# A change to a kernel

A Trainium2 kernel in Tile. Each change is traced through the code before it is run; then its result is given, and at the end why.

## The inputs

From the reference program:

~~~python
D_MODEL = 1024
BATCH = 1
SEQ = 256
DEPTH = 2
CHUNK = 64
Q_BLOCK = 128
NORM_EPS = 1e-6
MLA_HEADS = 8
MLA_Q_LORA = 512
MLA_KV_LORA = 256
MLA_NOPE = 128
MLA_ROPE = 64
MLA_V = 128
MLA_WIDTH = MLA_HEADS * MLA_V
ROPE_BASE = 10000.0
RWKV_HEAD = 64
RWKV_HEADS = D_MODEL // RWKV_HEAD
RWKV_WIDTH = RWKV_HEADS * RWKV_HEAD
RWKV_DECAY_LORA = 64
RWKV_AAA_LORA = 64
RWKV_SHIFT_COLS = 3 * RWKV_WIDTH + RWKV_DECAY_LORA + RWKV_AAA_LORA
RWKV_GN_EPS = 64e-5
GLA_HEADS = 4
GLA_KEY_WIDTH = D_MODEL // 2
GLA_WIDTH = D_MODEL
GLA_DK = GLA_KEY_WIDTH // GLA_HEADS
GLA_DV = GLA_WIDTH // GLA_HEADS
GLA_GATE_LORA = 16
GLA_GATE_NORM = 16.0
IN_SIZES = (
    MLA_Q_LORA, MLA_KV_LORA, MLA_ROPE, MLA_WIDTH,
    RWKV_SHIFT_COLS, RWKV_WIDTH,
    GLA_KEY_WIDTH, GLA_KEY_WIDTH, GLA_WIDTH, GLA_GATE_LORA, GLA_WIDTH,
    D_MODEL, D_MODEL, D_MODEL,
)
N_IN = sum(IN_SIZES)
kernel_name = "hybrid_mla_rwkv7_gla_stream_block"
_first_inputs = setup_inputs
~~~

The reference program's inputs, by name, type and shape:

~~~text
x: float32 [1, 256, 1024]
c: float32 [1, 1024]
positions: int32 [1, 256]
ada_w: float32 [2, 1024, 3072]
ada_b: float32 [2, 3072]
norm_pre: float32 [2, 1024]
norm_post: float32 [2, 1024]
w_in: float32 [2, 1024, 12240]
rwkv_mu: float32 [2, 3200]
mla_q_norm: float32 [2, 512]
mla_kv_norm: float32 [2, 256]
mla_w_uq: float32 [2, 512, 1536]
mla_w_ukv: float32 [2, 256, 2048]
mla_w_o: float32 [2, 1024, 1024]
rwkv_w0: float32 [2, 1024]
rwkv_w2: float32 [2, 64, 1024]
rwkv_a0: float32 [2, 1024]
rwkv_a2: float32 [2, 64, 1024]
rwkv_k_k: float32 [2, 1024]
rwkv_k_a: float32 [2, 1024]
rwkv_r_k: float32 [2, 16, 64]
rwkv_ln_w: float32 [2, 1024]
rwkv_ln_b: float32 [2, 1024]
rwkv_w_o: float32 [2, 1024, 1024]
gla_w2: float32 [2, 16, 512]
gla_b: float32 [2, 512]
gla_norm: float32 [2, 256]
gla_w_o: float32 [2, 1024, 1024]
w_out: float32 [2, 1024, 1024]
~~~

## The kernel

This version passes the check below. Parts that the changes do not touch are left out, as marked.

~~~python
import math
from contextlib import ExitStack
import numpy as np
import concourse.bass as bass
import concourse.tile as tile
from concourse import mybir
from concourse._compat import with_exitstack
F32 = mybir.dt.float32
BF16 = mybir.dt.bfloat16
F32R = mybir.dt.float32r
I32 = mybir.dt.int32
AF = mybir.ActivationFunctionType
ALU = mybir.AluOpType
AX = mybir.AxisListType
PSUM = bass.MemoryType.PSUM
DRAM = bass.MemoryType.DRAM
P = 128
T = 256
D = 1024
KD = 8
# ... lines 21 to 25 left out
GLA_SCALE = 128 ** -0.5
# ... lines 27 to 33 left out
S_GQ, S_GK, S_GV, S_GZ, S_GATE_C = 7, 9, 11, 15, 19
S_CQ, S_CKV, S_MZ, S_GATE_A, S_RZ, S_GATE_B = 29, 31, 32, 36, 40, 44
# ... lines 36 to 77 left out
):
    nc = tc.nc
    V, A, G, PE = nc.vector, nc.scalar, nc.gpsimd, nc.tensor
    const = ctx.enter_context(tc.tile_pool(name="const", bufs=1))
    wts = ctx.enter_context(tc.tile_pool(name="wts", bufs=2))
    lay = ctx.enter_context(tc.tile_pool(name="lay", bufs=1))
    skew = lay.tile([P, 48], F32, name="skew")
    dram = ctx.enter_context(tc.tile_pool(name="dram", bufs=2, space=DRAM))
    ps_d = ctx.enter_context(tc.tile_pool(name="ps_d", bufs=3, space=PSUM))
    ps_c = ctx.enter_context(tc.tile_pool(name="ps_c", bufs=2, space=PSUM))
    ps_m = ctx.enter_context(tc.tile_pool(name="ps_m", bufs=3, space=PSUM))
# ... lines 89 to 104 left out
    ident = cut(P)
    gmask = cut(128)
    amask = cut(P)
    halfsel = cut(2)
    sgn = cut(1)
    one_b = cut(1)
    ifreq = cut(1)
    eps6 = cut(1)
    gneps = cut(1)
# ... lines 114 to 116 left out
    def sums(ps, src, sel):
        for half in range(2):
            PE.matmul(ps[:, half], src[:, half * P:(half + 1) * P], sel, start=True, stop=True)
    def to_rows(pool, src, n, nm):
        hl = pool.tile([P, 2, 2, n], F32R, tag=f"hl{n}", name=f"hl{nm}", bufs=2)
        V.tensor_copy(hl[:, :, 0], src)
        V.tensor_sub(hl[:, :, 1], src, hl[:, :, 0].bitcast(F32))
        ps = ps_m.tile([2 * n, T], F32, tag="m", name=f"ptr{nm}")
        for half in range(2):
            PE.matmul(
                ps[:, half * P:(half + 1) * P], hl[:, half].rearrange("p a b -> p (a b)").bitcast(F32), ident,
                start=True, stop=True)
        rows = pool.tile([2 * n, T], F32R, tag=f"rows{n}", name=f"rows{nm}", bufs=2)
        A.copy(rows, ps)
        return rows
    def spread(ps, rows, j, sel):
        PE.matmul(ps, sel[:, j:j + 1].broadcast_to([sel.shape[0], P]), rows, start=True, stop=True)
    def spread2(ps, rows, j):
        PE.matmul(ps, pick8[:, j:j + 2].rearrange("p a b -> p (a b)"), rows, start=True, stop=True)
    G.memset(skew, 0.0)
    cosT = const.tile([P, T], F32, name="cosT")
    sinT = const.tile([P, T], F32, name="sinT")
    def rope_tables():
        with tc.tile_pool(name="rope", bufs=1, reuse_waits="tile") as rp:
# ... lines 141 to 181 left out
        L = Layer()
        L.par = const.tile([P, NPAR], F32, tag="par", name=f"par{l}", bufs=2)
        nc.sync.dma_start(L.par, par[l])
        L.mod = const.tile([P, 24], F32, tag="mod", name=f"mod{l}", bufs=2)
        L.der = const.tile([P, 25 + 8 + 8 + 8], F32, tag="der", name=f"der{l}", bufs=2)
        L.s1 = const.tile([P, 8], F32, tag="s1", name=f"s1_{l}", bufs=2)
        L.gcol = const.tile([P, 8], F32, tag="gcol", name=f"gcol{l}", bufs=2)
        L.p = lambda n, i=0, w=1: L.par[:, POFF[n] + i:POFF[n] + i + w]
        return L
    def derive(L):
        mu0 = POFF["mu_l"]
        G.tensor_scalar(L.der[:, 0:25], L.par[:, mu0:mu0 + 25], -1.0, 1.0, ALU.mult, ALU.add)
        G.tensor_scalar(L.der[:, 25:41], L.par[:, POFF["w0"]:POFF["w0"] + 16], 0.5, None, ALU.mult)
        G.tensor_scalar(L.der[:, 41:49], L.p("k_a", 0, 8), -1.0, 1.0, ALU.mult, ALU.add)
        L.omm = lambda n, i: L.der[:, POFF[n] - mu0 + i:POFF[n] - mu0 + i + 1]
# ... lines 197 to 202 stand in the diff
    since = [0]
    def interleave():
        since[0] += 1
        if pending and since[0] >= pending[0][0]:
            since[0] = 0
            pending.pop(0)[1]()
    def ada_part(L, l, slots, pool=None):
        for s in slots:
            for i in range(2):
                if pool is None:
# ... lines 213 to 220 left out
    def start(L, hl, firsts, order):
# ... lines 222 to 226 left out
        ss = ps_m.tile([P, 2, KD], F32, tag="m", name="ss0")
        for s in range(4):
            sq = pp.tile([P, 2, T], F32, tag="sq", name="sq0", bufs=2)
            A.activation(sq, xn[:, 2 * s:2 * s + 2], AF.Square)
            for i in range(2):
                sums(ss[:, :, 2 * s + i:2 * s + i + 1], sq[:, i], one_b)
        ri = rms_row(pp, ss, 1.0 / D, "0")
        for s in range(4):
            x2 = xn[:, 2 * s:2 * s + 2]
            V.tensor_mul(x2, x2, ri.unsqueeze(1).broadcast_to([P, 2, T]))
        slots, ks, left = [], [], {}
        def mm(w, ps, k):
            left[id(ps)] -= 1
# ... lines 240 to 246 stand in the diff
            if what == "a":
                k = len(ks)
                ada_part(L, 0, (k,), pp)
                ada_in(L, k, k + 1)
                hT = pp.tile([P, T], F32, tag="hT0", name="hT0", bufs=3)
                A.activation(hT, xn[:, k], AF.Identity, scale=L.s1[:, k:k + 1], bias=L.mod[:, k:k + 1])
                split(hhi[:, k], hlo[:, k], hT)
                ks.append(k)
                for w, ps in slots:
                    mm(w, ps, k)
            else:
                n, src, pool, tag = firsts[len(slots)]
# ... lines 259 to 269 left out
    def ada_in(L, k0=0, k1=8):
# ... lines 271 to 277 left out
    def weights(src, name, n=2048, pool=None, sub=None):
        out = []
        for c in range(0, n, CHUNK):
# ... lines 281 to 286 left out
            nc.sync.dma_start(wr, src[:, c:c + CHUNK])
            A.copy(hi, wr)
            (sub or V).tensor_sub(lo, wr, hi.bitcast(F32))
            out.append((hi, lo))
        return out
    def dense(ps, w, kt, i, act):
        ah, al = act
        at = i * kt * P
        hi, lo = w[at // CHUNK]
# ... lines 296 to 309 stand in the diff
    early, early_v = {}, {}
    def dense_pair(src, name, act, **how):
        if name in early:
            return early.pop(name)
        w = weights(src, name, **how)
        ps = ps_d.tile([P, 2, T], F32, tag="d", name=f"ps_{name}")
# ... lines 316 to 318 left out
    def split(hi, lo, src, scale=None):
        if scale is None:
            A.copy(hi, src)
# ... lines 322 to 325 left out
    def rms_row(pool, ss, inv, nm):
        r = pool.tile([P, 2, 1], F32, tag="rr", name=f"rr{nm}", bufs=2)
        V.tensor_reduce(r[:, :, 0], ss, AX.X, ALU.add)
        A.activation(r, r, AF.Sqrt, scale=inv, bias=eps6)
        V.reciprocal(r, r)
        rows = to_rows(pool, r, 1, nm)
        ps = ps_m.tile([P, T], F32, tag="m", name=f"ri{nm}")
# ... lines 333 to 352 left out
    def prenorm(L, hl, pp, xr, i):
# ... lines 354 to 357 left out
        for half in range(2):
# ... lines 359 to 362 left out
            for pr in range(2):
                for k in (2 * pr, 2 * pr + 1):
                    kk = half * 4 + k
# ... lines 366 to 369 left out
                ks = slice(half * 4 + 2 * pr, half * 4 + 2 * pr + 2)
                rows = slice(i * P, (i + 1) * P)
                split(hhi[:, ks, rows], hlo[:, ks, rows], hT[:, 2 * pr:2 * pr + 2])
    def shifted(L, dst, ps, name, i):
        A.activation(dst, ps, AF.Identity, scale=L.omm(name, i))
        V.scalar_tensor_tensor(dst[:, 1:T], ps[:, 0:T - 1], L.p(name, i), dst[:, 1:T], ALU.mult, ALU.add)
    def rw_prep(L, l, qp, h, sh):
        R = Layer()
        R.vs = rw.tile([P, 4, T], F32, tag="vs", name=f"vs{l}{qp}", bufs=2)
        R.AR = rw.tile([P, 4, 8, 2, 32], F32, tag="AR", name=f"AR{l}{qp}")
        R.BK = rw.tile([P, 4, 8, 2, 32], F32, tag="BK", name=f"BK{l}{qp}")
        R.GC = rw.tile([P, 4, 8], F32, tag="GC", name=f"GC{l}{qp}")
# ... lines 382 to 388 stand in the diff
            ks = rp.tile([P, 4, T], F32, name="ks")
            k2 = rp.tile([P, 4, T], F32, name="k2")
            rs = rp.tile([P, 4, T], F32, name="rs")
            G.memset(E1[:, :, :, 0:1], 1.0)
            for s in range(2):
                g2 = slice(2 * s, 2 * s + 2)
                pw = ps_m.tile([P, 2, T], F32, tag="m", name="pw")
                pa = ps_m.tile([P, 2, T], F32, tag="m", name="pa")
                tw = rp.tile([P, 2, T], F32, tag="t2", name="tw", bufs=3)
                ta = rp.tile([P, 2, T], F32, tag="t2", name="ta", bufs=3)
                for i in range(2):
                    c = slice((2 * s + i) * P, (2 * s + i + 1) * P)
                    PE.matmul(pw[:, i], lora[0:64, c], sh[0:64, :], start=True, stop=True)
                    PE.matmul(pa[:, i], lora[64:128, c], sh[64:128, :], start=True, stop=True)
                for i in range(2):
                    A.activation(tw[:, i], pw[:, i], AF.Tanh, scale=0.5, bias=L.hw0(qp * 4 + 2 * s + i))
                for i in range(2):
                    A.activation(ta[:, i], pa[:, i], AF.Tanh, scale=0.5, bias=L.ha0(qp * 4 + 2 * s + i))
                G.tensor_scalar(tw, tw, -0.5 * DECAY, -0.5 * DECAY, ALU.mult, ALU.add)
                cum = rp.tile([P, 2, T], F32, tag="t2", name="cum", bufs=3)
                for i in range(2):
                    V.tensor_tensor_scan(cum[:, i], m32, tw[:, i], 0.0, ALU.mult, ALU.add)
                A.activation(
                    E1[:, g2, :, 1:33].rearrange("p g c t -> p (g c) t"),
                    cum.rearrange("p g (c t) -> p (g c) t", t=32), AF.Exp)
                A.activation(E2[:, g2], cum, AF.Exp, scale=-1.0)
# ... lines 415 to 423 stand in the diff
                    g = 2 * s + i
                    j = qp * 4 + g
# ... lines 426 to 450 stand in the diff
                V.tensor_mul(k2[:, g2], k2[:, g2], bc)
                G.tensor_mul(av[:, g2], av[:, g2], k2[:, g2])
                def v3(ap):
                    return ap.rearrange("p g (c t) -> p (g c) t", t=32)
                e1 = E1[:, g2].rearrange("p g c t -> p (g c) t")
                ar = R.AR[:, g2].rearrange("p g c s t -> p (g c) s t")
                bk = R.BK[:, g2].rearrange("p g c s t -> p (g c) s t")
                V.scalar_tensor_tensor(ar[:, :, s], v3(k2[:, g2]), -1.0, e1[:, :, 0:32], ALU.mult, ALU.mult)
# ... lines 459 to 469 stand in the diff
    def rw_chain(L, l, qp, R, orw, rc):
        n = f"{l}{qp}"
        Gm = rc.tile([P, 8, 2, 2, 64], F32, name="Gm")
        for c4 in range(2):
            gr = [ps_c.tile([P, 4, 2, 64], F32, tag="c", name="gram") for _ in range(2)]
            for cc in range(4):
                ch = 4 * c4 + cc
                for gh in range(2):
                    for qi, g2 in ((0, 0), (0, 1), (1, 0), (1, 1)):
                        PE.matmul(
                            gr[qi][64 * g2:64 * g2 + 64, cc, gh],
# ... lines 481 to 490 left out
        for g2 in range(2):
# ... lines 492 to 496 left out
        Bb = rc.tile([P, 32, 32], F32, tag="s4", name="Bb", bufs=2)
# ... lines 498 to 501 left out
        Xb = rc.tile([P, 16, 32], F32, tag="s4", name="Xb", bufs=2)
# ... lines 503 to 516 left out
        Xs = rc.tile([P, 8, 2, 32], F32, name="Xs")
# ... lines 518 to 521 left out
        Y = rc.tile([P, 8, 2, 64], F32, tag="s4", name="Y", bufs=2)
        STs = [rc.tile([P, 4, 2, 64], F32, name=f"ST{i}") for i in range(2)]
        vals = [rc.tile([P, 2, 2, 2, 64], F32, name=f"vals{i}") for i in range(2)]
        for t in STs + vals:
            G.memset(t, 0.0)
        ST = None
        def rows(g2, x):
            return slice(64 * g2 + 32 * x, 64 * g2 + 32 * x + 32)
        def chan(qi):
            return slice(64 * qi, 64 * qi + 64)
        pairs = [(g2, gh) for g2 in range(2) for gh in range(2)]
        def by_token(ch):
            pt = ps_c.tile([P, 3, P], F32, tag="c", name="ptok")
            tk = None
            bks = rc.tile([P, 3 * P], F32, tag="bks", name="bks", bufs=1)
            bk, bv = bks[:, 0:2 * P], bks[:, 2 * P:3 * P]
            G.tensor_copy(bv.rearrange("p (g t) -> p g t", g=4), R.vs[:, :, 32 * ch:32 * ch + 32])
            PE.transpose(pt[:, 2], bv, ident)
            if ch < 7:
                G.tensor_mul(
                    bk.rearrange("p (g t) -> p g t", g=4), R.BK[:, :, ch].rearrange("p g s t -> p g (s t)"),
                    R.GC[:, :, ch:ch + 1].broadcast_to([P, 4, 64]))
                for gh in range(2):
                    PE.transpose(pt[:, gh], bk[:, gh * P:(gh + 1) * P], ident)
                tk = rc.tile([P, 2, P], F32, tag="tok", name="tok", bufs=2)
            for g2, gh in pairs:
                g = 2 * gh + g2
                A.copy(
                    vals[ch % 2][rows(g2, 1 - gh), :, gh, g2],
                    pt[32 * g:32 * g + 32, 2].rearrange("p (q v) -> p q v", q=2))
            if tk is not None:
# ... lines 553 to 663 stand in the diff
            else:
                V.scalar_tensor_tensor(tg, tg, 1.0, po, ALU.add, ALU.mult)
                (V if b == 2 and s == 3 else G).tensor_add(m, m, tg)
    def gla_gates(L, l, krgl, gp):
# ... lines 668 to 674 stand in the diff
            pg = ps_m.tile([P, 2, T], F32, tag="m", name="pg")
            for i in range(2):
                hd = 2 * s + i
                PE.matmul(pg[:, i], w2[64:80, hd * P:(hd + 1) * P], krgl[64:80, :], start=True, stop=True)
                A.activation(ab[:, hd], pg[:, i], AF.Abs, bias=L.p("gla_b", hd))
                V.tensor_scalar(mn[:, hd], pg[:, i], L.p("gla_b", hd), 0.0, ALU.add, ALU.min)
        A.activation(ab, ab, AF.Exp, scale=-1.0)
        A.activation(ab, ab, AF.Ln, bias=one_b)
        G.tensor_sub(mn, mn, ab)
        cum = big("cum")
        for hd in range(4):
            V.tensor_tensor_scan(cum[:, hd], m64, mn[:, hd], 0.0, ALU.mult, ALU.add)
        e1, e2, ke = big("e1"), big("e2"), big("ke")
        c4 = cum.rearrange("p h (c t) -> p (h c) t", t=64)
        A.activation(e1, cum, AF.Exp, scale=1.0 / 16)
        A.activation(e2, cum, AF.Exp, scale=-1.0 / 16)
        G.tensor_sub(
            ke.rearrange("p h (c t) -> p (h c) t", t=64),
            c4[:, :, 63:64].broadcast_to([P, 16, 64]), c4)
        A.activation(ke, ke, AF.Exp, scale=1.0 / 16)
# ... lines 695 to 701 stand in the diff
            return gp.tile([P, 2, T], F32, tag="g2", name=name, bufs=3)
        e1, e2, ke, el = gates
        qd = big("qd")
# ... lines 705 to 716 stand in the diff
        ks, qs = far[:, 0], far[:, 1]
        G.tensor_mul(ks[:, :, 0:64], kte[:, :, 0:64], el3[:, :, 1:2].broadcast_to([P, 4, 64]))
        G.tensor_copy(ks[:, :, 64:128], kte[:, :, 64:128])
        G.tensor_copy(qs[:, :, 0:64], qd[:, :, 128:192])
        G.tensor_mul(qs[:, :, 64:128], qd[:, :, 192:256], el3[:, :, 2:3].broadcast_to([P, 4, 64]))
        at = gp.tile([P, 2, 4, P], F32, tag="g4", name="at", bufs=6)
        for st in range(2):
            ts = slice(st * P, (st + 1) * P)
            pa = ps_m.tile([P, 4, P], F32, tag="m", name="pat")
            px = ps_m.tile([64, 4, 64], F32, tag="m", name="pax")
            for hd in range(4):
                PE.matmul(pa[:, hd], ki[:, hd, ts], qd[:, hd, ts], start=True, stop=True)
            for hd in range(4):
                PE.matmul(
                    px[:, hd], kte[:, hd, st * P:st * P + 64], qd[:, hd, st * P + 64:(st + 1) * P],
# ... lines 732 to 744 stand in the diff
            else:
                w = weights(win[l, S_GV + hd], f"gv{l}{hd}")
                ps = ps_d.tile([P, 2, T], F32, tag="d", name="ps_gv")
                for st in range(2):
# ... lines 749 to 754 stand in the diff
            V.tensor_copy(S, kv)
            po = ps_m.tile([P, 2, T], F32, tag="m", name="po")
            for dt in range(2):
                dc = slice(dt * P, (dt + 1) * P)
                PE.matmul(po[:, dt, 0:P], v[:, 0, dc], at[:, 0, hd], start=True, stop=True)
# ... lines 760 to 769 stand in the diff
        rn = to_rows(gp, rn, 4, f"g{l}")
        hi = [gp.tile([P, 4, T], F32R, tag="g4", name=f"ghi{i}", bufs=6) for i in range(2)]
        lo = [gp.tile([P, 4, T], F32R, tag="g4", name=f"glo{i}", bufs=6) for i in range(2)]
        for hd in range(4):
            o = og[hd // 2][:, 2 * (hd % 2):2 * (hd % 2) + 2]
            bc = ps_m.tile([P, T], F32, tag="m", name="gbc")
# ... lines 776 to 788 stand in the diff
                return mp.tile([P, 2, T], dt, tag=tag, name=name, bufs=slots[tag])
# ... lines 790 to 799 stand in the diff
            def compress(slot, npair, inv, gname, nm):
                cx, sqs = [], []
                ss = ps_m.tile([P, 2, npair], F32, tag="m", name=f"ss{nm}")
                for s in range(npair):
                    ps = dense_pair(win[l, slot + s], f"{nm}{l}{s}", h)
                    cx.append(pair("cx", "cx"))
# ... lines 806 to 812 stand in the diff
                for s in range(npair):
                    for i in range(2):
                        V.scalar_tensor_tensor(cx[s][:, i], cx[s][:, i], L.p(gname, 2 * s + i), ri, ALU.mult, ALU.mult)
                    if nm == "cq":
                        his.append(pair("cqhi", "cv", F32R))
                        los.append(pair("cqlo", "cv", F32R))
                    else:
                        parts = rw.tile([P, 2, 2, T], F32R, tag="vs", name=f"ckvp{l}", bufs=2)
                        his.append(parts[:, 0])
# ... lines 822 to 827 stand in the diff
            qn, qr, kn, vm = [], [], [], []
            for s in range(3):
                w = weights(uq[l, s], f"uq{l}{s}")
                for e in range(2):
                    ps = ps_d.tile([P, 2, T], F32, tag="d", name="ps_uq")
                    for i in range(2):
                        dense(ps[:, i], w, 4, 2 * e + i, cq)
                    if s < 2:
                        qt = pair("qn", "qk")
                        A.copy(qt, ps)
# ... lines 838 to 853 stand in the diff
                    ps = ps_d.tile([P, 2, T], F32, tag="d", name="ps_uk")
                    for i in range(2):
                        dense(ps[:, i], w, 2, 2 * e + i, ckv)
                    kn.append(pair("kn", "qk"))
                    A.copy(kn[-1], ps)
                w = weights(ukv[l, 2 * n + 1], f"uv{l}{n}", 1024)
                for st in range(2):
                    ps = ps_d.tile([P, 512], F32, tag="d", name="ps_uv")
                    dense_tok(ps, w, 2, 512, ckv, st)
                    t = pair("vm", "cv").rearrange("p a b -> p (a b)")
                    A.copy(t, ps)
                    vm.append(t)
# ... lines 866 to 871 stand in the diff
                blocks = [(scs[i][:, cols], i, slice(qt * P, (qt + 1) * P), slice(0, P * (qt + 1)))
                          for qt, cols in ((0, slice(0, P)), (1, slice(P, 384))) for i in range(2)]
                for two in (blocks[:2], blocks[2:]):
                    for o, i, qs, keys in two:
                        PE.matmul(o, qn[s][:, i, qs], kn[s][:, i, keys], start=True, stop=False)
                    for o, i, qs, keys in two:
                        g = slice(64 * i, 64 * i + 64)
                        PE.matmul(o, qr[s // 2][g, s % 2, qs], kr[g, keys], start=False, stop=True)
                for i in range(2):
                    hd = 2 * s + i
# ... lines 882 to 908 left out
                zs = zss[s]
# ... lines 910 to 914 left out
            oh = ((lambda k: his[k // 2][:, k % 2]), (lambda k: los[k // 2][:, k % 2]))
            filler(mp)
            project(mp, l, 1, S_GATE_A, h, oh, merged, "mz", 6, ahead=3)
    def rwkv_out(L, l, h, orw, pool):
        hi = rw.tile([P, KD, T], F32R, tag="AR", name=f"rhi{l}")
        lo = rw.tile([P, KD, T], F32R, tag="BK", name=f"rlo{l}")
        zss = [silu2(pool, win[l, S_RZ + s], f"rz{l}{s}", h, "mz", 6) for s in range(4)]
        for s in range(4):
            s2 = slice(2 * s, 2 * s + 2)
            zs = zss[s]
            V.tensor_mul(zs, zs, orw[:, s2])
            split(hi[:, s2], lo[:, s2], zs)
        return hi, lo
    def finish(L, Ln, l, h, merged, roh, fp):
# ... lines 929 to 953 left out
        for i in range(2):
# ... lines 955 to 963 left out
            if Ln is not None:
                nc.scalar.dma_start(xsrc[l + 1][i], xo[i])
                prenorm(Ln, hl, fp, xo[i], i)
                if i == 0:
                    early_v[l + 1] = rw.tile([P, 2, 2, T], F32, tag="vs", name=f"v{l + 1}", bufs=2)
                    evs = []
                    for hd in range(2):
                        w = weights(win[l + 1, S_GV + hd], f"gv{l + 1}{hd}")
                        evs.append((w, ps_d.tile([P, 2, T], F32, tag="d", name="ps_gv")))
# ... lines 973 to 977 left out
    L = load_params(0)
    hl = new_h(0)
    with tc.tile_pool(name="pre", bufs=1, side="right", reuse_waits="tile") as pp:
        ct = pp.tile([P, D], F32, tag="adaw", name="ct", bufs=6)
        A.activation(ct, cb, AF.Tanh, scale=0.5)
# ... lines 983 to 989 left out
    rw = ctx.enter_context(tc.tile_pool(name="rw", bufs=1))
    for l in range(DEPTH):
        h = parts_of(hl)
        derive(L)
        merged = lay.tile([P, KD, T], F32, tag="merged", name=f"merged{l}")
        sh = lay.tile([P, T], F32, tag="sh", name=f"sh{l}")
        krgl = lay.tile([P, T], F32, tag="krgl", name=f"krgl{l}")
        orw = rw.tile([P, KD, T], F32, tag="orw", name=f"orw{l}")
        ps = dense_pair(win[l, S_LORA], f"lora{l}", h)
        shifted(L, sh, ps[:, 0], "mu_l", 0)
        A.activation(sh[0:64], sh[0:64], AF.Tanh)
        A.copy(krgl[0:80], ps[0:80, 1])
        glap = ExitStack()
        gp = glap.enter_context(tc.tile_pool(name=f"gla{l}", bufs=1, side="right", reuse_waits="tile"))
        gates = gla_gates(L, l, krgl, gp)
# ... lines 1005 to 1011 stand in the diff
            if l + 1 < DEPTH:
# ... lines 1013 to 1025 stand in the diff
                interleave()
            hl = finish(L, Ln, l, h, merged, roh, fp)
        L = Ln
def _perm_r():
    idx = np.empty(1024, np.int64)
    for qp in range(2):
        for g in range(4):
            for qi in range(2):
                h = 4 * (2 * qp + qi) + g
                j = qp * 4 + g
                idx[j * 128 + 64 * qi:j * 128 + 64 * qi + 64] = h * 64 + np.arange(64)
    return idx
def _w_in_columns():
    r = _perm_r()
    nat = np.arange
    cq, ckv, kr, mz = 0, 512, 768, 832
    rr, rk, rv, wl, al, rz = 1856, 2880, 3904, 4928, 4992, 5056
    gq, gk, gv, gl, gz = 6080, 6592, 7104, 8128, 8144
# ... lines 1044 to 1063 left out
def _constants():
    p = np.arange(128)
    f = np.float32
    ident = np.eye(128, dtype=f)
# ... lines 1068 to 1080 left out
def _layout(inputs):
# ... lines 1082 to 1085 left out
    win = i["w_in"][:, :, np.maximum(cols, 0)]
# ... lines 1087 to 1091 left out
    wo = np.stack([i["gla_w_o"], i["mla_w_o"], i["rwkv_w_o"][:, r]], 1)
# ... lines 1093 to 1117 left out
def kernel(**inputs):
# ... lines 1119 to 1122 left out
    for name, a in _layout(inputs).items():
        a = np.ascontiguousarray(a)
        arrays[f"in_{name}_dram"] = a
        args.append(nc.dram_tensor(f"in_{name}_dram", a.shape, mybir.dt.from_np(a.dtype), kind="ExternalInput").ap())
    args.append(nc.dram_tensor("out_0_dram", (256, 1024), F32, kind="ExternalOutput").ap())
# ... lines 1128 to 1131 left out
~~~

## The check

Each version is built for the chip and then run in the instruction-level simulator with its race detector on. The run must end, and the outputs must be finite and agree with the reference within bounds. A version can fail by a data race, a semaphore race, a deadlock, NaN or inf, wrong values, a read of memory that it has not written, or a refusal by the build. The simulator fills memory that was never written with NaN and refuses most reads of bytes that still belong to an earlier tile. Tile gives a tile its slot at its first write; tiles of one tag take their slots in the order in which the code first writes them, while other ready work may be reordered; a deadlock over slots is found when the kernel is built. The race detector takes semaphore waits and drains, with what follows from them, as order. Queue order serves between TensorE's matmuls and transposes, except in the row-tile case below; on another engine it does not order a compute instruction's write after an earlier compute instruction's read, whatever the distance. It also counts as data races, when nothing orders them, two engines on one PSUM bank and 32-partition quadrant, reads included; two matmuls from different row tiles of one tiling mode into one bank and quadrant; and two Pool instructions in which different Q7 cores both read or both write the same 16 partitions, the cores being counted from each operand's start partition. A wait on an engine's compute instruction covers its earlier compute instructions. Most reads of SBUF or PSUM bytes last written under another tensor's name are refused, padding included.

## Change 1, to the kernel above

~~~diff
--- before.py
+++ after.py
@@ -197,6 +197,9 @@
         L.hw0 = lambda j: L.der[:, 25 + j:26 + j]
         L.ha0 = lambda j: L.der[:, 33 + j:34 + j]
         L.omka = lambda j: L.der[:, 41 + j:42 + j]
+    last = [None]
+    def behind():
+        return tc.issue_after(last[0].ins)
     pending = []
     def ada_later(every, steps):
         pending.extend((every, f) for f in steps)
@@ -240,7 +243,7 @@
             ws = slice(k * P, (k + 1) * P)
             for i, (hi, lo) in enumerate(w):
                 for j, (wt, at) in enumerate(((hi, hhi), (hi, hlo), (lo, hhi))):
-                    PE.matmul(
+                    last[0] = PE.matmul(
                         ps[:, i], wt[:, ws], at[:, k],
                         start=False, stop=i == 1 and j == 2 and left[id(ps)] == 0)
         for what in order:
@@ -296,14 +299,14 @@
         at %= CHUNK
         seq = [(w_, a_, k) for k in range(kt) for w_, a_ in ((hi, ah), (hi, al), (lo, ah))]
         for i, (wt, act, k) in enumerate(seq):
-            PE.matmul(
+            last[0] = PE.matmul(
                 ps, wt[:, at + k * P:at + (k + 1) * P], act(k), start=i == 0, stop=i == len(seq) - 1)
     def dense_tok(ps, w, kt, n, act, st):
         ah, al = act
         seq = [(j, a_, k) for k in range(kt) for j, a_ in ((0, ah), (0, al), (1, ah))]
         for i, (j, act, k) in enumerate(seq):
             wt = w[k * n // CHUNK][j]
-            PE.matmul(
+            last[0] = PE.matmul(
                 ps, act(k)[:, st * P:(st + 1) * P], wt[:, k * n % CHUNK:k * n % CHUNK + n],
                 start=i == 0, stop=i == len(seq) - 1,
             )
@@ -382,7 +385,7 @@
         n = f"{l}{qp}"
         with tc.tile_pool(name=f"rp{n}", bufs=1, side="right", reuse_waits="tile") as rp:
             lora = rp.tile([P, 512], F32, name="lora")
-            nc.sync.dma_start(lora, w2a2[l, :, qp * 512:(qp + 1) * 512])
+            nc.scalar.dma_start(lora, w2a2[l, :, qp * 512:(qp + 1) * 512])
             E1 = rp.tile([P, 4, 8, 33], F32, name="E1")
             E2 = rp.tile([P, 4, T], F32, name="E2")
             av = rp.tile([P, 4, T], F32, name="av")
@@ -415,9 +418,16 @@
                 G.tensor_scalar(av[:, g2], ta, 0.5, 0.5, ALU.mult, ALU.add)
             G.tensor_copy(R.GC, E1[:, :, :, 32])
             ssk = ps_m.tile([P, 2, 8], F32, tag="m", name="ssk")
+            def pair_sums(ps, src, s):
+                with behind():
+                    for i in range(2):
+                        g = 2 * s + i
+                        sums(ps[:, :, 2 * g:2 * g + 2], src[:, i], halfsel)
             for s in range(2):
                 g2 = slice(2 * s, 2 * s + 2)
                 ps = dense_pair(win[l, S_RK[qp] + s], f"rk{n}{s}", h)
+                if s:
+                    pair_sums(ssk, sq, 0)
                 kam = rp.tile([P, 2, T], F32, tag="t2", name="kam", bufs=3)
                 sq = rp.tile([P, 2, T], F32, tag="t2", name="sq", bufs=3)
                 for i in range(2):
@@ -426,25 +436,27 @@
                     shifted(L, ks[:, g], ps[:, i], "mu_k", j)
                     G.tensor_scalar(k2[:, g], ks[:, g], L.p("k_k", j), None, ALU.mult)
                     A.activation(sq[:, i], k2[:, g], AF.Square)
-                    sums(ssk[:, :, 2 * g:2 * g + 2], sq[:, i], halfsel)
                     G.tensor_scalar(kam[:, i], av[:, g], L.p("k_a", j), L.omka(j), ALU.mult, ALU.add)
                 V.tensor_mul(ks[:, g2], ks[:, g2], kam)
-            rn = rp.tile([P, 2, 8], F32, name="rn")
-            A.activation(rn, ssk, AF.Sqrt)
-            V.tensor_scalar_max(rn, rn, 1e-12)
-            V.reciprocal(rn, rn)
-            rn = to_rows(rp, rn, 8, f"rn{n}")
             bonp = ps_m.tile([P, 2, 8], F32, tag="m", name="bonp")
             for s in range(2):
                 g2 = slice(2 * s, 2 * s + 2)
                 ps = dense_pair(win[l, S_RR[qp] + s], f"rr{n}{s}", h)
+                if s == 0:
+                    pair_sums(ssk, sq, 1)
+                    rn = rp.tile([P, 2, 8], F32, name="rn")
+                    A.activation(rn, ssk, AF.Sqrt)
+                    V.tensor_scalar_max(rn, rn, 1e-12)
+                    V.reciprocal(rn, rn)
+                    rn = to_rows(rp, rn, 8, f"rn{n}")
+                else:
+                    pair_sums(bonp, br, 0)
                 br = rp.tile([P, 2, T], F32, tag="t2", name="br", bufs=3)
                 for i in range(2):
                     g = 2 * s + i
                     j = qp * 4 + g
                     shifted(L, rs[:, g], ps[:, i], "mu_r", j)
                     V.scalar_tensor_tensor(br[:, i], rs[:, g], L.p("r_k", j), ks[:, g], ALU.mult, ALU.mult)
-                    sums(bonp[:, :, 2 * g:2 * g + 2], br[:, i], halfsel)
                 bc = ps_m.tile([P, 2, T], F32, tag="m", name="bc")
                 for i in range(2):
                     spread2(bc[:, i], rn, 2 * (2 * s + i))
@@ -459,11 +471,13 @@
                 V.tensor_mul(ar[:, :, 1 - s], v3(rs[:, g2]), e1[:, :, 1:33])
                 G.tensor_mul(bk[:, :, s], v3(av[:, g2]), v3(E2[:, g2]))
                 G.tensor_mul(bk[:, :, 1 - s], v3(ks[:, g2]), v3(E2[:, g2]))
-            bon = rp.tile([P, 2, 8], F32, name="bon")
-            A.copy(bon, bonp)
-            R.bon = to_rows(rw, bon, 8, f"bon{n}")
             for s in range(2):
                 ps = dense_pair(win[l, S_RV[qp] + s], f"rv{n}{s}", h)
+                if s == 0:
+                    pair_sums(bonp, br, 1)
+                    bon = rp.tile([P, 2, 8], F32, name="bon")
+                    A.copy(bon, bonp)
+                    R.bon = to_rows(rw, bon, 8, f"bon{n}")
                 for i in range(2):
                     shifted(L, R.vs[:, 2 * s + i], ps[:, i], "mu_v", qp * 4 + 2 * s + i)
         return R
@@ -553,111 +567,121 @@
                 A.copy(tk, pt[:, 0:2])
             return tk
         ahead = by_token(0)
-        for ch in range(8):
-            last = ch == 7
-            tk = ahead
-            val = vals[ch % 2]
-            def of_state(ps, s):
-                if ST is not None:
+        def steps():
+            nonlocal ahead, ST
+            for ch in range(8):
+                last = ch == 7
+                tk = ahead
+                val = vals[ch % 2]
+                def of_state(ps, s):
+                    if ST is not None:
+                        for g2, gh in pairs:
+                            PE.matmul(
+                                ps[rows(g2, gh)].rearrange("p q v -> p (q v)"), R.AR[:, 2 * gh + g2, ch, s ^ gh],
+                                ST[:, 2 * gh + g2].rearrange("p q v -> p (q v)"), start=True, stop=False)
+                def of_chunk(ps, s, r, g2, gh, qi):
+                    t = 32 * (s ^ gh)
+                    PE.matmul(
+                        ps[rows(g2, gh), qi], Gm[r, ch, qi, gh, t:t + 32], val[r, qi, gh, g2],
+                        start=ST is None, stop=ST is None or qi == 1)
+                z = ps_c.tile([P, 2, 64], F32, tag="c", name="z")
+                of_state(z, 0)
+                for qi in range(2):
+                    for g2, gh in pairs:
+                        of_chunk(z, 0, rows(g2, 1 - gh), g2, gh, qi)
+                zs = rc.tile([P, 2, 64], F32, tag="zs", name="zs", bufs=2)
+                V.tensor_copy(zs, z)
+                u = ps_c.tile([P, 2, 64], F32, tag="c", name="u")
+                for qi in range(2):
                     for g2, gh in pairs:
                         PE.matmul(
-                            ps[rows(g2, gh)].rearrange("p q v -> p (q v)"), R.AR[:, 2 * gh + g2, ch, s ^ gh],
-                            ST[:, 2 * gh + g2].rearrange("p q v -> p (q v)"), start=True, stop=False)
-            def of_chunk(ps, s, r, g2, gh, qi):
-                t = 32 * (s ^ gh)
-                PE.matmul(
-                    ps[rows(g2, gh), qi], Gm[r, ch, qi, gh, t:t + 32], val[r, qi, gh, g2],
-                    start=ST is None, stop=ST is None or qi == 1)
-            z = ps_c.tile([P, 2, 64], F32, tag="c", name="z")
-            of_state(z, 0)
-            for qi in range(2):
+                            u[rows(g2, gh), qi], Xs[rows(g2, gh), ch, qi], zs[rows(g2, gh), qi],
+                            start=True, stop=True)
                 for g2, gh in pairs:
-                    of_chunk(z, 0, rows(g2, 1 - gh), g2, gh, qi)
-            zs = rc.tile([P, 2, 64], F32, tag="zs", name="zs", bufs=2)
-            V.tensor_copy(zs, z)
-            u = ps_c.tile([P, 2, 64], F32, tag="c", name="u")
-            for qi in range(2):
-                for g2, gh in pairs:
-                    PE.matmul(
-                        u[rows(g2, gh), qi], Xs[rows(g2, gh), ch, qi], zs[rows(g2, gh), qi],
-                        start=True, stop=True)
-            for g2, gh in pairs:
-                V.tensor_copy(val[rows(g2, gh), :, gh, g2], u[rows(g2, gh)])
-            if not last:
-                ahead = by_token(ch + 1)
-                sp = ps_c.tile([P, 4, 64], F32, tag="c", name="sp")
-                for gh in range(2):
-                    for qi in range(2):
-                        PE.matmul(
-                            sp[chan(qi), 2 * gh:2 * gh + 2].rearrange("p g v -> p (g v)"), tk[:, gh, chan(qi)],
-                            val[:, qi, gh].rearrange("p g v -> p (g v)"), start=True, stop=True)
-                STn = STs[ch % 2]
-                if ST is None:
-                    for qi in range(2):
-                        V.tensor_copy(STn[chan(qi), :, qi], sp[chan(qi)])
-                else:
-                    gst = rc.tile([P, 4, 64], F32, tag="gst", name="gst", bufs=1)
-                    for qi in range(2):
-                        G.tensor_mul(
-                            gst[chan(qi)], ST[chan(qi), :, qi],
-                            R.GC[chan(qi), :, ch:ch + 1].broadcast_to([64, 4, 64]))
-                    for qi in range(2):
-                        V.tensor_add(STn[chan(qi), :, qi], sp[chan(qi)], gst[chan(qi)])
-            y = ps_c.tile([P, 2, 64], F32, tag="c", name="y")
-            of_state(y, 1)
-            for qi in range(2):
-                for g2, gh in pairs:
-                    of_chunk(y, 1, chan(g2), g2, gh, qi)
-            A.copy(Y[:, ch], y)
-            if not last:
-                ST = STn
-        mean = rc.tile([P, 16], F32, name="mean")
-        var = rc.tile([P, 16], F32, name="var")
-        Yh = Y.rearrange("p c q v -> p (c q) v")
-        V.tensor_reduce(mean, Yh, AX.X, ALU.add)
-        V.tensor_scalar_mul(mean, mean, 1.0 / 64)
-        V.tensor_sub(Yh, Yh, mean.unsqueeze(2).broadcast_to([P, 16, 64]))
-        ysq = rc.tile([P, 16, 64], F32, tag="s4", name="ysq", bufs=2)
-        A.activation(ysq, Yh, AF.Square)
-        V.tensor_reduce(var, ysq, AX.X, ALU.add)
-        A.activation(var, var, AF.Sqrt, scale=1.0 / 64, bias=gneps)
-        V.reciprocal(var, var)
-        V.tensor_mul(Yh, Yh, var.unsqueeze(2).broadcast_to([P, 16, 64]))
-        for c4 in range(2):
-            ps = ps_c.tile([P, 4, P], F32, tag="c", name="yT")
-            for cc in range(4):
-                PE.transpose(ps[:, cc], Y[:, 4 * c4 + cc].rearrange("p q d -> p (q d)"), ident)
-            for g in range(4):
-                j = qp * 4 + g
-                A.activation(
-                    orw[:, j, c4 * P:(c4 + 1) * P].rearrange("p (c t) -> p c t", t=32),
-                    ps[:, :, rows(g % 2, g // 2)], AF.Identity, scale=L.p("ln_w", j), bias=L.p("ln_b", j))
-        for s in range(2):
-            bc = ps_c.tile([P, 2, T], F32, tag="c", name="bc2")
-            for i in range(2):
-                spread2(bc[:, i], R.bon, 2 * (2 * s + i))
-            bv = rc.tile([P, 2, T], F32, tag="vb", name="bv", bufs=2)
-            V.tensor_mul(bv, R.vs[:, 2 * s:2 * s + 2], bc)
-            o = orw[:, qp * 4 + 2 * s:qp * 4 + 2 * s + 2]
-            G.tensor_add(o, o, bv)
+                    V.tensor_copy(val[rows(g2, gh), :, gh, g2], u[rows(g2, gh)])
+                if not last:
+                    ahead = by_token(ch + 1)
+                    sp = ps_c.tile([P, 4, 64], F32, tag="c", name="sp")
+                    for gh in range(2):
+                        for qi in range(2):
+                            PE.matmul(
+                                sp[chan(qi), 2 * gh:2 * gh + 2].rearrange("p g v -> p (g v)"), tk[:, gh, chan(qi)],
+                                val[:, qi, gh].rearrange("p g v -> p (g v)"), start=True, stop=True)
+                    STn = STs[ch % 2]
+                    if ST is None:
+                        for qi in range(2):
+                            V.tensor_copy(STn[chan(qi), :, qi], sp[chan(qi)])
+                    else:
+                        gst = rc.tile([P, 4, 64], F32, tag="gst", name="gst", bufs=1)
+                        for qi in range(2):
+                            G.tensor_mul(
+                                gst[chan(qi)], ST[chan(qi), :, qi],
+                                R.GC[chan(qi), :, ch:ch + 1].broadcast_to([64, 4, 64]))
+                        for qi in range(2):
+                            V.tensor_add(STn[chan(qi), :, qi], sp[chan(qi)], gst[chan(qi)])
+                y = ps_c.tile([P, 2, 64], F32, tag="c", name="y")
+                of_state(y, 1)
+                for qi in range(2):
+                    for g2, gh in pairs:
+                        of_chunk(y, 1, chan(g2), g2, gh, qi)
+                A.copy(Y[:, ch], y)
+                if not last:
+                    ST = STn
+            mean = rc.tile([P, 16], F32, name="mean")
+            var = rc.tile([P, 16], F32, name="var")
+            Yh = Y.rearrange("p c q v -> p (c q) v")
+            V.tensor_reduce(mean, Yh, AX.X, ALU.add)
+            V.tensor_scalar_mul(mean, mean, 1.0 / 64)
+            V.tensor_sub(Yh, Yh, mean.unsqueeze(2).broadcast_to([P, 16, 64]))
+            ysq = rc.tile([P, 16, 64], F32, tag="s4", name="ysq", bufs=2)
+            A.activation(ysq, Yh, AF.Square)
+            V.tensor_reduce(var, ysq, AX.X, ALU.add)
+            A.activation(var, var, AF.Sqrt, scale=1.0 / 64, bias=gneps)
+            V.reciprocal(var, var)
+            V.tensor_mul(Yh, Yh, var.unsqueeze(2).broadcast_to([P, 16, 64]))
+            for c4 in range(2):
+                ps = ps_c.tile([P, 4, P], F32, tag="c", name="yT")
+                for cc in range(4):
+                    PE.transpose(ps[:, cc], Y[:, 4 * c4 + cc].rearrange("p q d -> p (q d)"), ident)
+                for g in range(4):
+                    j = qp * 4 + g
+                    A.activation(
+                        orw[:, j, c4 * P:(c4 + 1) * P].rearrange("p (c t) -> p c t", t=32),
+                        ps[:, :, rows(g % 2, g // 2)], AF.Identity, scale=L.p("ln_w", j), bias=L.p("ln_b", j))
+            for s in range(2):
+                bc = ps_c.tile([P, 2, T], F32, tag="c", name="bc2")
+                for i in range(2):
+                    spread2(bc[:, i], R.bon, 2 * (2 * s + i))
+                bv = rc.tile([P, 2, T], F32, tag="vb", name="bv", bufs=2)
+                V.tensor_mul(bv, R.vs[:, 2 * s:2 * s + 2], bc)
+                o = orw[:, qp * 4 + 2 * s:qp * 4 + 2 * s + 2]
+                G.tensor_add(o, o, bv)
+        return steps
     def silu2(pool, src, name, h, tag, bufs=2):
         ps = dense_pair(src, name, h)
         t = pool.tile([P, 2, T], F32, tag=tag, name="tz", bufs=bufs)
         A.activation(t, ps, AF.Tanh, scale=0.5)
         V.scalar_tensor_tensor(t, t, 1.0, ps, ALU.add, ALU.mult)
         return t
-    def project(pool, l, b, gate_slot, h, oh, merged, tag, bufs=2, ahead=1):
+    def project(pool, l, b, gate_slot, h, oh, merged, tag, bufs=2, ahead=1, hooks=()):
         def gate(s):
             pg = dense_pair(win[l, gate_slot + s], f"gt{l}{b}{s}", h)
             tg = pool.tile([P, 2, T], F32, tag=tag, name="tg", bufs=bufs)
             A.activation(tg, pg, AF.Tanh, scale=0.5)
             return tg
+        hooks = dict(hooks)
         tgs = [gate(s) for s in range(ahead)]
         for s in range(4):
             if s + ahead < 4:
                 tgs.append(gate(s + ahead))
             tg = tgs[s]
+            if ("gate", s) in hooks:
+                with behind():
+                    hooks["gate", s]()
             po = dense_pair(wo[l, b, s], f"wo{l}{b}{s}", oh)
+            if ("wo", s) in hooks:
+                with behind():
+                    hooks["wo", s]()
             m = merged[:, 2 * s:2 * s + 2]
             if b == 0:
                 V.scalar_tensor_tensor(m, tg, 1.0, po, ALU.add, ALU.mult)
@@ -668,7 +692,7 @@
         def big(name):
             return gp.tile([P, 4, T], F32, tag="g4", name=name, bufs=6)
         w2 = gp.tile([P, 512], F32, tag="g2", name="gw2", bufs=3)
-        nc.sync.dma_start(w2[64:80], gw2[l])
+        nc.scalar.dma_start(w2[64:80], gw2[l])
         ab = big("ab")
         mn = big("mn")
         for s in range(2):
@@ -695,7 +719,7 @@
         el = gp.tile([P, 16], F32, name="el")
         G.tensor_copy(el, e1.rearrange("p h (c t) -> p (h c) t", t=64)[:, :, 63])
         return e1, e2, ke, el
-    def gla(L, l, h, gates, merged, gp):
+    def gla(L, l, h, gates, merged, gp, steps):
         def big(name):
             return gp.tile([P, 4, T], F32, tag="g4", name=name, bufs=6)
         def small(name):
@@ -705,12 +729,15 @@
         for s in range(2):
             g2 = slice(2 * s, 2 * s + 2)
             ps = dense_pair(win[l, S_GQ + s], f"gq{l}{s}", h)
-            V.scalar_tensor_tensor(qd[:, g2], ps, GLA_SCALE, e1[:, g2], ALU.mult, ALU.mult)
+            A.activation(qd[:, g2], ps, AF.Copy, scale=GLA_SCALE)
+            V.tensor_mul(qd[:, g2], qd[:, g2], e1[:, g2])
         for s in range(2):
             g2 = slice(2 * s, 2 * s + 2)
             ps = dense_pair(win[l, S_GK + s], f"gk{l}{s}", h)
-            V.tensor_mul(e2[:, g2], e2[:, g2], ps)
-            V.tensor_mul(ke[:, g2], ke[:, g2], ps)
+            kk = small("kk")
+            A.copy(kk, ps)
+            V.tensor_mul(e2[:, g2], e2[:, g2], kk)
+            V.tensor_mul(ke[:, g2], ke[:, g2], kk)
         ki, kte = e2, ke
         el3 = el.rearrange("p (h c) -> p h c", c=4)
         far = gp.tile([P, 2, 4, P], F32, tag="g4", name="far", bufs=6)
@@ -732,13 +759,12 @@
                     start=True, stop=True)
             V.tensor_mul(at[:, st], pa, amask.unsqueeze(1).broadcast_to([P, 4, P]))
             A.copy(at[0:64, st, :, 64:128], px)
-        kt = gp.tile([P, 4, P], F32, name="kt")
-        pk = ps_m.tile([P, 4, P], F32, tag="m", name="pk")
-        for hd in range(4):
-            PE.transpose(pk[:, hd], ks[:, hd], ident)
-        A.copy(kt, pk)
         og = [big(f"og{i}") for i in range(2)]
         ss = ps_m.tile([P, 2, 4], F32, tag="m", name="gss")
+        sqs = []
+        def row_sums(hd):
+            with behind():
+                sums(ss[:, :, hd:hd + 1], sqs[hd][:, 0], one_b)
         for hd in range(4):
             if l in early_v and hd < 2:
                 v = early_v[l][:, hd]
@@ -749,6 +775,15 @@
                     dense_tok(ps[:, st], w, KD, 256, h, st)
                 v = gp.tile([P, 2, T], F32, tag="v", name="v", bufs=2)
                 A.copy(v, ps)
+            if hd == 0:
+                with behind():
+                    kt = gp.tile([P, 4, P], F32, name="kt")
+                    pk = ps_m.tile([P, 4, P], F32, tag="m", name="pk")
+                    for hd in range(4):
+                        PE.transpose(pk[:, hd], ks[:, hd], ident)
+                    A.copy(kt, pk)
+            else:
+                row_sums(hd - 1)
             kv = ps_m.tile([P, T], F32, tag="m", name="kv")
             PE.matmul(kv, kt[:, hd], v[:, 0], start=True, stop=True)
             S = gp.tile([P, T], F32, tag="S", name="S", bufs=2)
@@ -760,10 +795,12 @@
                 PE.matmul(po[:, dt, P:T], v[:, 1, dc], at[:, 1, hd], start=True, stop=False)
                 PE.matmul(po[:, dt, P:T], S[:, dc], qs[:, hd], start=False, stop=True)
             sq = small("gsq")
+            sqs.append(sq)
             A.activation(sq, po, AF.Square)
             V.tensor_copy(og[hd // 2][:, 2 * (hd % 2):2 * (hd % 2) + 2], po)
-            G.tensor_add(sq[:, 0], sq[:, 0], sq[:, 1])
-            sums(ss[:, :, hd:hd + 1], sq[:, 0], one_b)
+            V.tensor_add(sq[:, 0], sq[:, 0], sq[:, 1])
+        zss = [silu2(gp, win[l, S_GZ], f"gz{l}0", h, "g2", 3)]
+        row_sums(3)
         rn = gp.tile([P, 2, 4], F32, name="grn")
         A.activation(rn, ss, AF.Sqrt, scale=1.0 / 256, bias=eps6)
         V.reciprocal(rn, rn)
@@ -776,13 +813,14 @@
             spread(bc, rn, hd, pick4)
             for dt in range(2):
                 V.scalar_tensor_tensor(o[:, dt], o[:, dt], L.p("gla_norm", dt), bc, ALU.mult, ALU.mult)
-            zs = silu2(gp, win[l, S_GZ + hd], f"gz{l}{hd}", h, "g2", 3)
-            G.tensor_mul(o, o, zs)
+            if hd:
+                zss.append(silu2(gp, win[l, S_GZ + hd], f"gz{l}{hd}", h, "g2", 3))
+            G.tensor_mul(o, o, zss[hd])
             s2 = slice(2 * (hd % 2), 2 * (hd % 2) + 2)
             split(hi[hd // 2][:, s2], lo[hd // 2][:, s2], o)
         oh = ((lambda k: hi[k // 4][:, k % 4]), (lambda k: lo[k // 4][:, k % 4]))
-        project(gp, l, 0, S_GATE_C, h, oh, merged, "g2", 3)
-    def mla(L, l, h, krgl, merged, filler):
+        project(gp, l, 0, S_GATE_C, h, oh, merged, "g2", 3, hooks={("wo" if l == 0 else "gate", 0): steps})
+    def mla(L, l, h, krgl, merged, filler, steps):
         with tc.tile_pool(name=f"mla{l}", bufs=1, side="right", reuse_waits="tile") as mp:
             slots = {"cx": 3, "rot": 2, "cv": 4, "qk": 6}
             def pair(name, tag, dt=F32):
@@ -790,10 +828,11 @@
             def rotate(ps, name):
                 a = pair("rota", "rot")
                 b = pair("rotb", "rot")
-                V.tensor_mul(a, ps, cosT.unsqueeze(1).broadcast_to([P, 2, T]))
+                A.copy(a, ps)
                 for q in range(4):
                     src, dst = slice(32 * (q ^ 1), 32 * (q ^ 1) + 32), slice(32 * q, 32 * q + 32)
-                    V.tensor_mul(b[dst], ps[src], sinT[src].unsqueeze(1).broadcast_to([32, 2, T]))
+                    V.tensor_mul(b[dst], a[src], sinT[src].unsqueeze(1).broadcast_to([32, 2, T]))
+                V.tensor_mul(a, a, cosT.unsqueeze(1).broadcast_to([P, 2, T]))
                 r = pair(name, "cx")
                 G.tensor_add(r, a, b)
                 return r
@@ -806,7 +845,7 @@
                     A.copy(cx[s], ps)
                     sq = pair("csq", "rot")
                     A.activation(sq, ps, AF.Square)
-                    G.tensor_add(sq[:, 0], sq[:, 0], sq[:, 1])
+                    V.tensor_add(sq[:, 0], sq[:, 0], sq[:, 1])
                     sums(ss[:, :, s:s + 1], sq[:, 0], one_b)
                 ri = rms_row(mp, ss, inv, nm)
                 his, los = [], []
@@ -822,6 +861,16 @@
                         los.append(parts[:, 1])
                     split(his[s], los[s], cx[s])
                 return (lambda k: his[k // 2][:, k % 2]), (lambda k: los[k // 2][:, k % 2])
+            pk = ps_m.tile([P, T], F32, tag="m", name="pkr")
+            for q in range(2):
+                PE.matmul(pk[64 * q:64 * q + 64], ident[0:64, 0:64], krgl[0:64, :], start=True, stop=True)
+            kr = mp.tile([P, T], F32, tag="kr", name="kr", bufs=1)
+            krb = pair("krb", "rot")[:, 0]
+            V.tensor_mul(kr, pk, cosT)
+            for q in range(4):
+                src, dst = slice(32 * (q ^ 1), 32 * (q ^ 1) + 32), slice(32 * q, 32 * q + 32)
+                V.tensor_mul(krb[dst], pk[src], sinT[src])
+            G.tensor_add(kr, kr, krb)
             cq = compress(S_CQ, 2, 1.0 / 512, "q_norm", "cq")
             ckv = compress(S_CKV, 1, 1.0 / 256, "kv_norm", "ckv")
             zss = [silu2(mp, win[l, S_MZ + s], f"mz{l}{s}", h, "mz", 6) for s in range(2)]
@@ -838,16 +887,6 @@
                         qn.append(qt)
                     else:
                         qr.append(rotate(ps, "qr"))
-            pk = ps_m.tile([P, T], F32, tag="m", name="pkr")
-            for q in range(2):
-                PE.matmul(pk[64 * q:64 * q + 64], ident[0:64, 0:64], krgl[0:64, :], start=True, stop=True)
-            kr = mp.tile([P, T], F32, tag="kr", name="kr", bufs=1)
-            krb = pair("krb", "rot")[:, 0]
-            V.tensor_mul(kr, pk, cosT)
-            for q in range(4):
-                src, dst = slice(32 * (q ^ 1), 32 * (q ^ 1) + 32), slice(32 * q, 32 * q + 32)
-                V.tensor_mul(krb[dst], pk[src], sinT[src])
-            G.tensor_add(kr, kr, krb)
             def keys_values(n):
                 w = weights(ukv[l, 2 * n], f"uk{l}{n}", 1024)
                 for e in range(2):
@@ -866,6 +905,8 @@
             his, los = [], []
             for n in range(2):
                 keys_values(n)
+            with behind():
+                steps()
             for s in range(4):
                 po = None
                 scs = [ps_m.tile([P, 384], F32, tag="m", name="sc") for _ in range(2)]
@@ -1005,7 +1046,7 @@
         R = rw_prep(L, l, 0, h, sh)
         Ln = None
         with tc.tile_pool(name=f"rc{l}0", bufs=1, reuse_waits="tile") as rc:
-            rw_chain(L, l, 0, R, orw, rc)
+            steps = rw_chain(L, l, 0, R, orw, rc)
             if l == 0:
                 ada_later(4, [lambda s=s, L=L: ada_part(L, 0, (s,)) for s in range(8, 12)])
                 ada_later(1, [lambda L=L: ada_gate(L)])
@@ -1013,13 +1054,13 @@
                 Ln = load_params(l + 1)
                 ada_later(6, [lambda s=s, L=Ln, l=l: ada_part(L, l + 1, (s,)) for s in range(12)])
                 ada_later(1, [lambda L=Ln: ada_in(L), lambda L=Ln: ada_gate(L)])
-            gla(L, l, h, gates, merged, gp)
+            gla(L, l, h, gates, merged, gp, steps)
             glap.close()
             R = rw_prep(L, l, 1, h, sh)
         with tc.tile_pool(name=f"rc{l}1", bufs=1, reuse_waits="tile") as rc:
-            rw_chain(L, l, 1, R, orw, rc)
+            steps = rw_chain(L, l, 1, R, orw, rc)
             roh = []
-            mla(L, l, h, krgl, merged, lambda pool: roh.extend(rwkv_out(L, l, h, orw, pool)))
+            mla(L, l, h, krgl, merged, lambda pool: roh.extend(rwkv_out(L, l, h, orw, pool)), steps)
         with tc.tile_pool(name=f"fin{l}", bufs=1, side="right", reuse_waits="tile") as fp:
             while pending:
                 since[0] = 99
~~~

### Trace

1. Hunks in order.
- `last`/`behind()`: a record of the newest dense matmul, and an ordering block built on it.
- `mm`, `dense`, `dense_tok`: their matmuls now set `last[0]`.
- `rw_prep`: the `lora` load is issued from the scalar queue. Sums into `ssk` and `bonp` (tag "m") are delayed by one dense pair. `rn` and `bon` move into the loops. `sq` and `br` (tag "t2", 3 slots) live longer.
- `rw_chain`: the chunk loop and tail become a returned `steps()`.
- `project`: gains hooks. `gla_gates`: the `gw2` load moves to the scalar queue.
- `gla`: ScalarE reads q and k out of PSUM, with a new tile `kk` in "g2". The `kt`/`pk` block moves into the head loop. Row sums are delayed, and the first z gate comes earlier.
- `mla`: `rotate` copies PSUM first, the `kr` block moves ahead of `compress`, `csq` is added on VectorE, and `steps()` runs after `keys_values`.
- Main loop: passes `steps` on.

2. Is `last[0]` set before its first use? In layer 0, `start` traces dense matmuls before any `behind()`. `rw_prep`'s first delayed sum follows them. In `steps()`, `last = ch == 7` is a local of that function and does not rebind the outer list. The edge points from a later instruction to an earlier one on TensorE, so it adds no backward edge.

3. `rw_prep` sums, s = 0: `sq` and `kam` are written, with no sum. s = 1: `pair_sums(ssk, sq, 0)` is called while `sq` still names the first trip's tile, covering g = 0, 1. The new `sq` and `kam` follow. In the r loop at s = 0, `pair_sums(ssk, sq, 1)` fills g = 2, 3, so `ssk[:, :, 0:8]` is complete before `A.activation(rn, ssk, AF.Sqrt)`. The "t2" order is sq0, kam0, sq1, kam1, br0, br1. When sq1 and kam1 need slots, sq0's reader is already traced. When br0 is written, sq1's reader is too. br0 is summed at r s = 1 and br1 at v s = 0, each under its own argument. All 8 columns of `bonp` stand before `A.copy(bon, bonp)`.

4. "m" has three slots here. `ssk` is released by the Sqrt before `bonp`'s first write, which now comes at r s = 1. `bc` and the transposed rows come one after another. No tile has to wait for one whose reader comes later in the code.

5. `steps()`: `nonlocal ahead, ST` binds names that `rw_chain` assigns (`ST = None`, `ahead = by_token(0)`). Trip ch = 0 has ST None, so `of_state` emits nothing and `of_chunk` starts each group. ch = 1 reads STs[0]. ch = 7 skips the update and writes Y[:, 7]. The order inside is unchanged.

6. Do R's buffers outlast the delay? "vs" has 2 slots. For qp 0 of layer 1 the live tiles are `early_v[1]` and `R.vs`, and `steps` runs in `project`, before qp 1's `rw_prep`. For qp 1 the live ones are `R.vs` and `ckvp`. Both fit. `rhi`/`rlo` on AR/BK come in `filler`, after `steps()`. The `rc` pool is still open around `gla` and `mla`.

7. `gla`, q and k: `A.activation(qd..., AF.Copy, scale=GLA_SCALE)` reads PSUM and writes fp32 SBUF. ScalarE may do both. `kk` is written by `A.copy` before its two readers, and "g2" has 3 slots. The product is the same arithmetic apart from rounding.

8. `gla` head loop. The outer line is `for hd in range(4):`. Under `if hd == 0:` and `with behind():` stands a second `for hd in range(4):` with `PE.transpose(pk[:, hd], ks[:, hd], ident)`. Neither `if` nor `with` opens a scope in Python. Does the outer `hd` survive? It does not: after the inner loop `hd` is 3 for the rest of the first trip. The outer iterator then sets 1, 2, 3 on later trips.

9. First trip by hand with hd = 3: `v` was already made for head 0. `kv` uses `kt[:, 3]`, and `po` uses `at[:, 0, 3]`, `at[:, 1, 3]` and `qs[:, 3]`. Then `V.tensor_copy(og[hd // 2][:, 2 * (hd % 2):2 * (hd % 2) + 2], po)` writes og[1][:, 2:4] instead of og[0][:, 0:2]. The trip for 1 writes og[0][:, 2:4], 2 writes og[1][:, 0:2], and 3 writes og[1][:, 2:4] again. `sqs` is a list in trip order, so the `row_sums(0..3)` calls still find four entries.

10. Does another line write og[0][:, 0:2]? `og = [big(f"og{i}") for i in range(2)]` only makes tiles. The final loop at hd = 0 takes `o = og[0][:, 0:2]`, and `V.scalar_tensor_tensor(o[:, dt], o[:, dt], ...)` reads it first. No printed line writes it earlier. The left-out lines of this stretch are few, and the diff context shows the whole head loop.

11. What lies in those bytes? Tag "g4" has 6 slots. `ab`, `mn`, `cum`, `e1`, `e2` and `ke` take all six, so `qd`, `far`, `at`, `og0` and `og1` take used ones. og[0] gets its slot at its first write, on trip 1, which covers only columns 2:4. Columns 0:2 (2 x 256 fp32, 2048 bytes a partition) still belong to an earlier tile. The values would be finite leftovers, but the read itself is refused.

12. Remaining places. "g2" after the heads: gsq3 and tz0 are live while `row_sums(3)` reads gsq3, within 3 slots. "m" in the head loop holds `gss`, `kv`, `po`, with `pk` released by `A.copy(kt, pk)` before `po`. In `rotate`, `a[src]` and `sinT[src]` start in the same quadrant, and the in-place cosine multiply follows the four reads, a same-engine dependency for which Tile places the waits. The `kr` block reads `krgl[0:64]`, written before `mla`, and "rot" has 2 slots for `krb` and later pairs. Both loads moved to the scalar queue are plain copies, which that queue can issue.

13. Weighing: nothing found closes a slot cycle or breaks an operand rule. The rebound `hd` is certain on every schedule. It gives wrong head products too, but those only show in the outputs at the end, while the read of og[0][:, 0:2] in layer 0 comes first. The forecast is a refused read of bytes that still hold another tile's data.

Verdict before the run: it reads memory that it has not written, or goes out of bounds (chance of passing: 2 in 100).

### Result

The version read memory that it had not written, or went out of bounds.

~~~text
RuntimeError: Attempt to read data for sbuf tensor og0_1480 (id: 238) accessed memory that's potentially conflicting with
  - e2_736 (line 693, id: 120)
~~~

## Trying a fix

Steps 8 to 11 found it: `hd` left at 3 keeps head 0's product out of og[0][:, 0:2]. The message's `og0_1480` is that tile; `e2_736` is the earlier "g4" tile, made at line 693 in `big`. The inner loop needs its own name.

~~~diff
--- before.py
+++ after.py
@@ -780,6 +780,6 @@
                     kt = gp.tile([P, 4, P], F32, name="kt")
                     pk = ps_m.tile([P, 4, P], F32, tag="m", name="pk")
-                    for hd in range(4):
-                        PE.transpose(pk[:, hd], ks[:, hd], ident)
+                    for kh in range(4):
+                        PE.transpose(pk[:, kh], ks[:, kh], ident)
                     A.copy(kt, pk)
             else:
~~~

With `kh` in the transposes, the outer `hd` stays 0, so the four trips write all four halves of `og` and each head uses its own `kt`, `at` and `qs`. No tile, slot or instruction is added. The risk is a second fault in code the refused read cut off, chiefly the delayed `steps()`, `rotate` or a left-out line. Slot counts for "g4", "g2", "m" and "vs" came out sufficient, so a pass is likely. Chance of passing: 90 in 100.

The patched version passed the check.

The pass confirms the cause: only the inner loop's name changed, and the read of og[0][:, 0:2] is now accepted. The patch cures the fault, because head 0 writes its own slice from its own operands; it adds no order and gives up no part of the change. No other printed place needs the same mend. The hunks passed together, none tested alone, and the patched version was not run on a chip.

## Why change 1 failed

The deciding rule is the check's: most reads of bytes that still belong to an earlier tile are refused. That `if` and `with` open no scope is Python's rule. Before the change the transpose loop stood ahead of the head loop, whose iterator then set `hd` afresh for each head. By the code, a chip would compute with leftover bytes and with head 3's operands for head 0 (not run).

The trace in hindsight. Steps 8 to 11 decided it, and they hold: the size recounts to 2 x 256 x 4 = 2048 bytes a partition.

Step 10 is false in "The left-out lines of this stretch are few": with the diff, every line of `gla` is printed, so none is left out, which makes its conclusion firmer. Its words "the diff context shows the whole head loop" are false too: nine lines of that loop, from `else:` to `for st in range(2):` and from `V.tensor_copy(S, kv)` to the first `PE.matmul(po[:, dt, 0:P], ...)`, stand only in the kernel listing, and none of them writes `og`.

The message settles the refused read. The patched version, which differs only in the loop name, settles for the simulator the places closed in steps 2 to 7 and 12. The wrong head products of step 9 come from the same rebinding, and the patched version does not have them.

To carry over. When a block with its own `for` is moved inside another loop and not into a function of its own, whether or not it stands under `if` or `with`, check whether it rebinds the outer loop's variable, then list which slices the rest of that trip writes and which are read later unwritten.
